# A change to a kernel

A Trainium2 kernel in raw Bass. Each change is traced through the code before it is run; then its result is given, and at the end why.

## The inputs

From the reference program:

~~~python
D_MODEL = 2048
BATCH = 1
SEQ = 256
DEPTH = 1
N_META = 16
EPS = 1e-6
HG_HEADS = 8
HG_KDIM = 128
HG_VDIM = 128
HG_WIDTH_K = HG_HEADS * HG_KDIM
HG_WIDTH_V = HG_HEADS * HG_VDIM
HG_CHUNK = 64
AT_HEADS = 8
AT_HDIM = 128
AT_WIDTH = AT_HEADS * AT_HDIM
IDX_HEADS = 16
IDX_HDIM = 64
IDX_TOPK_MAX = 256
Q_BLOCK = 128
D_FF = 5632
CONV_W = 3
IN_SIZES = (HG_WIDTH_K, HG_WIDTH_K, HG_WIDTH_V, HG_WIDTH_V,
            AT_WIDTH, AT_WIDTH, AT_WIDTH,
            IDX_HEADS * IDX_HDIM, IDX_HDIM, IDX_HEADS,
            D_MODEL, D_MODEL)
D_IN = sum(IN_SIZES)
kernel_name = "hgrn2_dsa_gated_hybrid_block"
_drawn_inputs = setup_inputs
def setup_inputs(seed: int = 0) -> dict:
    key = jax.random.key(seed)
    ks = jax.random.split(key, 20)
    nrm = jax.random.normal
    f32 = jnp.float32
    def gain(k, shape):
        return 1.0 + 0.02 * nrm(k, shape, f32)
    return {
        "x": nrm(ks[0], (BATCH, SEQ, D_MODEL), f32),
        "meta_tokens": nrm(ks[1], (N_META, D_MODEL), f32),
        "attn_norm_w": gain(ks[2], (DEPTH, D_MODEL)),
        "w_in": nrm(ks[3], (DEPTH, D_MODEL, D_IN), f32) * D_MODEL ** -0.5,
        "hgrn_lb_logits": 0.5 * nrm(ks[4], (DEPTH + 1, HG_WIDTH_K), f32),
        "hgrn_norm_w": gain(ks[5], (DEPTH, HG_VDIM)),
        "idx_k_norm_w": gain(ks[6], (DEPTH, IDX_HDIM)),
        "w_branch_hgrn": nrm(ks[7], (DEPTH, HG_WIDTH_V, D_MODEL), f32) * HG_WIDTH_V ** -0.5,
        "w_branch_dsa": nrm(ks[8], (DEPTH, AT_WIDTH, D_MODEL), f32) * AT_WIDTH ** -0.5,
        "w_out": nrm(ks[9], (DEPTH, D_MODEL, D_MODEL), f32) * D_MODEL ** -0.5,
        "ffn_norm_w": gain(ks[10], (DEPTH, D_MODEL)),
        "w_ffn_gate": nrm(ks[11], (DEPTH, D_MODEL, D_FF), f32) * D_MODEL ** -0.5,
        "w_ffn_up": nrm(ks[12], (DEPTH, D_MODEL, D_FF), f32) * D_MODEL ** -0.5,
        "ffn_conv_w": nrm(ks[13], (DEPTH, CONV_W, D_FF), f32) * CONV_W ** -0.5,
        "ffn_conv_b": 0.01 * nrm(ks[14], (DEPTH, D_FF), f32),
        "w_ffn_down": nrm(ks[15], (DEPTH, D_FF, D_MODEL), f32) * D_FF ** -0.5,
        "final_norm_w": gain(ks[16], (D_MODEL,)),
    }
def setup_inputs(seed=0):
    import zlib
    import numpy as np
    out = dict(_drawn_inputs(seed))
    spreads = {}
    factors = {'attn_norm_w': 2.87,
     'hgrn_lb_logits': 2.773,
     'hgrn_norm_w': 6.902,
     'idx_k_norm_w': 3.861,
     'ffn_norm_w': 3.937,
     'ffn_conv_b': 28.5,
     'final_norm_w': 8.42}
    for name, (base, spread) in spreads.items():
        noise = np.random.default_rng([zlib.crc32(name.encode()), seed]).standard_normal(out[name].shape)
        drawn = base * np.exp(spread * noise) if base else spread * noise
        out[name] = __import__('jax').numpy.asarray(drawn.astype(out[name].dtype))
    for name, factor in factors.items():
        out[name] = (out[name] * factor).astype(out[name].dtype)
    return out
~~~

## The kernel

This version passes the check below. Parts that the changes do not touch are left out, as marked.

~~~python
from contextlib import ExitStack
import concourse.bass as bass
from concourse import mybir
F32 = mybir.dt.float32
F32R = mybir.dt.float32r
ACT = mybir.ActivationFunctionType
ALU = mybir.AluOpType
AX = mybir.AxisListType
ds = bass.ds
P = 128
D = 2048
KT = D // P
META, SEQ = 16, 256
T = META + SEQ
T0 = META - 2
TQ = T - T0
HEADS = 8
FF = 5632
FT = FF // P
FH = FT // 2
CH = 16
IDXH = 16
TOPK = 64
EPS = 1e-6
SCALE = float(P) ** -0.5
BIG = 2.0 ** 100
FUTURE = -2.0 ** 126
TAKEN = -2.0 ** 127
KEYS = 64 + IDXH
EARLY = 7
U_KI = 0
U_IQ = U_KI + 2
U_QFI = U_IQ + 8
U_GATE = U_QFI + 24
U_ATT = U_GATE + 32
U_G = U_ATT + 24
U_MERGE = U_G + 8
U_OUT = U_MERGE + 16
U_FF = U_OUT + 16
U_DOWN = U_FF + 2 * FH
U_FF2 = U_DOWN + FH
U_DOWN2 = U_FF2 + 2 * FH
U_END = U_DOWN2 + FH
C_HQ, C_HG, C_AQ, C_IQ, C_IK, C_IW, C_GA, C_GB = 0, 3072, 4096, 7168, 8192, 8256, 8272, 10320
V_ATTN, V_FFN, V_LB0, V_LB1, V_HGN, V_IDXK, V_CB = 0, 16, 32, 40, 48, 49, 50
V_A = 94
V_C0, V_C1, V_B = 0, 44, 88
V_C2, V_C = 0, 44
LEVELS = 8
TURN_AT = (21, 22, 23, 24, 25, 27, 28, 29)
OUTPUT_AT = (22, 23, 24, 25, 27, 28, 29, 30)
END = META + P
ZB = HEADS * T * 4
class Steps:
    def __init__(self, sem):
        self.sem, self.base, self.per, self.i, self.j = sem, 0, 0, None, 0
    def enter(self, i, per):
        self.base, self.i, self.per, self.j = self.base + self.j, i, per, 0
    def leave(self, times):
        assert self.j == self.per, (self.j, self.per)
        self.base, self.i, self.j = self.base + self.per * times, None, 0
    def value(self):
        return self.base + self.j if self.i is None else self.i * self.per + (self.base + self.j)
    def link(self, eng, ins):
        ins.then_inc(self.sem, 1)
        self.j += 1
        eng.wait_ge(self.sem, self.value())
def hybrid_block(nc, x, meta_tokens, attn_norm_w, w_in, hgrn_lb_logits, hgrn_norm_w, idx_k_norm_w,
# ... lines 69 to 71 left out
    with ctx:
        SLAB = 212832
        ctx.enter_context(nc.sbuf_tensor("slab", [P, SLAB // 4], F32))
        ORIGIN = 16512
        def at(name, offset, shape, dt=F32):
            size = 4
            for n in shape[1:]:
                size *= n
            assert offset + size <= SLAB, (name, offset + size)
            return nc.alloc_sbuf_tensor_at(name, shape, dt, offset=ORIGIN + offset, align_bytes=8)
# ... lines 82 to 87 left out
        UA = 98304
# ... lines 89 to 92 left out
        R = [133120 + ZB * j for j in range(9)]
        m_hi = at("m_hi", R[0], [P, KT, TQ], F32R)
        m_lo = at("m_lo", R[0] + 16512, [P, KT, TQ], F32R)
        BIAS = R[8] + 64
        STG = R[8] + 2304
        CON = STG + 4112
# ... lines 99 to 106 left out
        z_q, z_k = z_qf[:, 0:HEADS, :], z_qf[:, HEADS:2 * HEADS, :]
# ... lines 108 to 119 left out
        ki = at("ki", R[7] + 6592, [P, T])
        xs = [at(f"xs{a}", R[5 + a], [P, 2, HEADS, P]) for a in range(2)]
        xq_all = at("xq_all", R[5], [P, HEADS, SEQ])
        k_meta = at("k_meta", R[5] + 8192, [P, HEADS, CH])
# ... lines 124 to 148 left out
        HRES = R[0] + 2 * FH * SEQ * 4
# ... lines 150 to 178 left out
        rstat = at("rstat", CON + 2304, [P, 8])
        iw_tok = at("iw_tok", CON + 2336, [P, 2, IDXH])
        pairs_meta = at("pairs_meta", CON + 2464, [P, HEADS, 2, CH])
        ps = [ctx.enter_context(nc.psum_tensor(f"ps{i}", [P, 512], F32)) for i in range(8)]
        gate_spill = nc.dram_tensor("gate_spill", (P, 2 * KT, TQ), F32).ap()
        h_spill = nc.dram_tensor("h_spill", (SEQ, D), F32).ap()
        def sem(name):
            return ctx.enter_context(nc.semaphore(name))
# ... lines 187 to 206 left out
        key_lo = sem("key_lo")
        meta_turned = sem("meta_turned")
        meta_weighted = sem("meta_weighted")
        meta_rounded = sem("meta_rounded")
        x_sum = sem("x_sum")
        x_rstd = sem("x_rstd")
        x_std = sem("x_std")
        x_diag = sem("x_diag")
        x_spread = sem("x_spread")
        x_rs_ready = sem("x_rs_ready")
        x_turned = sem("x_turned")
        uh_ready = sem("uh_ready")
        ul_ready = sem("ul_ready")
        norm_turned = sem("norm_turned")
        norm_ready = sem("norm_ready")
        vec_turned = sem("vec_turned")
        vec_ready = sem("vec_ready")
        lb_diff = sem("lb_diff")
        lb_exp = sem("lb_exp")
        key_sq = sem("key_sq")
        key_sum = sem("key_sum")
        key_std = sem("key_std")
        key_ready = sem("key_ready")
        iw_ready = sem("iw_ready")
        iq_staged = sem("iq_staged")
        scored = sem("scored")
        relu_done = sem("relu_done")
        score_added = sem("score_added")
        score_masked = sem("score_masked")
        chosen = sem("chosen")
        bias_ready = sem("bias_ready")
        sig_ready = sem("sig_ready")
        forget_ready = sem("forget_ready")
        log_ready = sem("log_ready")
        masks_made = sem("masks_made")
        intra_zeroed = sem("intra_zeroed")
        span_ready = sem("span_ready")
        decay_ready = sem("decay_ready")
        x_made = sem("x_made")
        summed = sem("summed")
        gram_done = sem("gram_done")
        gram_taken = sem("gram_taken")
        top_taken = sem("top_taken")
        diag_done = sem("diag_done")
        diag_taken = sem("diag_taken")
        meta_span = sem("meta_span")
        meta_decay = sem("meta_decay")
        meta_made = sem("meta_made")
        all_decay = sem("all_decay")
        xq_ready = sem("xq_ready")
        meta_done = sem("meta_done")
        pm_done = sem("pm_done")
        meta_taken = sem("meta_taken")
        vm_done = sem("vm_done")
        hv_turned = sem("hv_turned")
        hv_copied = sem("hv_copied")
        o_made = sem("o_made")
        o_out = sem("o_out")
        spilled = [sem("spilled0"), sem("spilled1")]
        qkv_staged = sem("qkv_staged")
        v_turned = sem("v_turned")
        logits = sem("logits")
        v_copied = sem("v_copied")
        max_ready = sem("max_ready")
        exp_done = sem("exp_done")
        p_ready = sem("p_ready")
        p_turned = sem("p_turned")
        p_copied = sem("p_copied")
        pv_done = sem("pv_done")
        ya_hi_ready = sem("ya_hi_ready")
        ya_ready = sem("ya_ready")
        o_sq_ready = sem("o_sq_ready")
        o_sum = sem("o_sum")
# ... lines 280 to 333 left out
        N_PANELS = U_END // 2
        split = (U_DOWN // 2 + FH // 4, U_DOWN2 // 2 + FH // 4)
        loads = [2 if U_MERGE <= 2 * p < U_OUT or p in split else 1 for p in range(N_PANELS)]
        landed_by = [16 * sum(loads[p % 2:p + 1:2]) for p in range(N_PANELS)]
        def x_bank(k):
            return ps[(k % EARLY + 4) % 7]
        def x_part(n):
            if n <= EARLY:
                return n - 1, x_bank(n - 1)[:, 0:P], slice(META, END)
            if n <= 2 * EARLY:
                return n - EARLY - 1, x_bank(n - EARLY - 1)[:, 2 * P:3 * P], slice(END, T)
            return n - EARLY - 1, x_bank(n - EARLY - 1)[:, 0:2 * P], slice(META, T)
        def down_at(j, i):
            q = 4 * (j // 2) + i
            return q // FH, q % FH
        def down_bank(half, chunk, u, t):
            return 4 * ((chunk + half + 1) % 2) + 2 * t + u
        def chunk_cols(c, t, u):
            return h_tok[c][:, t, :].rearrange("p (g u c) -> p u g c", u=2, c=P)[:, u, :, :]
        @block.sync
        def _(sp):
            def vector(tile, row, src, n, done):
                sp.dma_start(vec_rows[row:row + n, tile, :], src.rearrange("a (r c) -> (a r) c", c=P)).then_inc(done, 16)
# ... lines 357 to 364 left out
            def load(p, slot, source):
                sp.wait_ge(lo_ready, 2 * p - 2)
                sp.dma_start(raw[slot][:], source).then_inc(landed[slot], 16)
            def columns(first, count, source, c0):
                with sp.Fori(0, count // 2) as i:
                    for b in range(2):
                        load(2 * i + (first + b), (first + b) % 2, source[:, :, ds(512 * i + (c0 + 256 * b), 256)])
# ... lines 372 to 423 left out
        def _(pool):
# ... lines 425 to 442 left out
            with pool.Fori(1, 4) as i:
                for j in range(2):
                    pool.wait_ge(scored, 4 * i + (2 * j - 2))
                    pool.tensor_copy(iq_st[j][:], iq[:, ds(2 * i + j, 1), 2:TQ].rearrange("p a t -> p (a t)"))\
                        .then_inc(iq_staged, 1)
            pool.wait_ge(score_added, IDXH + 2)
            for t in range(2):
                w = END + P * t
# ... lines 451 to 459 left out
            def keep_where(tile, pattern, base, cm, last=False):
                ins = pool.affine_select(out=tile, in_=tile, compare_op=ALU.is_ge, fill=0.0, base=base,
                                         pattern=pattern, channel_multiplier=cm)
                if last:
                    ins.then_inc(masks_made, 1)
                else:
                    steps.link(pool, ins)
# ... lines 467 to 483 left out
            def stage_head(h):
                for n, t0 in enumerate((T0, 0, 0)):
                    pool.tensor_copy(qkv_st[:, n, t0:T], z_att[:, ds(h + 8 * n, 1), t0:T].rearrange("p a t -> p (a t)"))\
                        .then_inc(qkv_staged, 1)
# ... lines 488 to 497 left out
            def gate_pair(n, slot):
                pool.dma_start(gates[slot][:], gate_spill[:, :, :].rearrange("p (g k) t -> p g k t", g=2)
                               [:, :, n, :]).then_inc(gate_in[slot], 16)
            def scale_gates(slot, count):
                pool.wait_ge(gate_in[slot], count)
                pool.tensor_tensor(gates[slot][:], gates[slot][:],
                                   x_rs[:, T0:T].rearrange("p (a t) -> p a t", a=1).to_broadcast([P, 2, TQ]), ALU.mult)\
                    .then_inc(gate_scaled, 1)
# ... lines 506 to 517 left out
            def x_quad(q):
                for a in range(4):
                    for k in range(4):
                        pool.dma_start(x_sh[q % 2][32 * a:32 * a + 32, k, :].rearrange("j (b i) -> j b i", i=32),
                                       x_blocks[a, :, 4 * q + k, :, :]).then_inc(x_sh_in[q % 2], 16)
            def squares(n, tile, last=False):
                pool.wait_ge(out_free, n + 3)
                src = h_res[:, tile, :].rearrange("p a t -> p (a t)")
                ins = pool.tensor_tensor(h_sq[:], src, src, ALU.mult)
                if last:
                    ins.then_inc(ssq_ready, 1)
                else:
                    steps.link(pool, ins)
                    steps.link(pool, pool.tensor_tensor(ssq[:], ssq[:], h_sq[:], ALU.add))
# ... lines 532 to 558 left out
        def _(pe):
            mm = nc.tensor.matmul
            def products(acc, s, ks, mov_hi, mov_lo, wk=None, first=0, last=KT - 1):
                for k in ks:
                    mm(acc, w_hi[s][:, k, :], mov_hi(k), start=(k == first), stop=False)
                    mm(acc, w_hi[s][:, k, :], mov_lo(k), start=False, stop=False)
                    ins = mm(acc, w_lo[s][:, k, :], mov_hi(k), start=False, stop=(k == last))
                return ins
            def tokens(t0, hi=u_hi, lo=u_lo, end=T):
                return lambda k: hi[:, k, t0:end], lambda k: lo[:, k, t0:end]
            def project(n, s, bank, t0, parts=((0, KT),), between=()):
                pe.wait_ge(lo_ready, n + 1)
                for q, (a, b) in enumerate(parts):
                    ins = products(ps[bank][:, 0:T - t0], s, range(a, b), *tokens(t0))
                    if q == len(parts) - 1:
                        ins.then_inc(projected, 1)
                    if q < len(between):
                        between[q]()
            def warm_up(n):
                for _ in range(n):
                    mm(ps[7][:, 0:P], ones[:], ones[:], start=True, stop=True)
            pe.wait_ge(consts, 4)
            warm_up(3)
# ... lines 582 to 584 left out
            def turn(out, t, k):
                return nc.tensor.transpose(out, x_tok[t][:, P * k:P * k + P], ident[:])
            pe.wait_ge(meta_zeroed, 1)
            pe.wait_ge(x_in[0], 16)
# ... lines 589 to 604 left out
            def turn_rest(k):
                pe.wait_ge(ul_ready, k + 1)
                if k >= 2 * EARLY:
                    turn(x_bank(k)[:, 0:P], 1, k)
                turn(x_bank(k)[:, P:2 * P], 2, k).then_inc(x_turned, 1)
            keys_acc = ps[7][0:KEYS, 0:T]
            def keys_high(k):
                pe.wait_ge(ul_ready, k + EARLY + 1)
                mm(keys_acc, w_hi[0][:, k, 0:KEYS], u_hi[:, k, :], start=(k == 0), stop=False)
                mm(keys_acc, w_hi[0][:, k, 0:KEYS], u_lo[:, k, :], start=False, stop=False)
            def keys_low(k):
                return mm(keys_acc, w_lo[0][:, k, 0:KEYS], u_hi[:, k, :], start=False, stop=(k == KT - 1))
            for k in range(EARLY, EARLY + 4):
                turn_rest(k)
# ... lines 619 to 636 left out
            def turn_vectors():
                pe.wait_ge(vec_in, 16 * 10)
                for n, rows in enumerate((V_A, V_B, V_C)):
                    ins = nc.tensor.transpose(ps[4 + n][:, 0:rows], vec_rows[0:rows, n, :], ident[0:rows, 0:rows])
                ins.then_inc(vec_turned, 1)
            def spread_roots():
                pe.wait_ge(x_diag, 3)
                mm(ps[2][:, 0:T], ones[:], diag[:, P - META:3 * P], start=True, stop=True).then_inc(x_spread, 1)
            def key_squares():
                pe.wait_ge(key_sq, 1)
                pe.wait_ge(vec_ready, 3)
                mm(ps[2][:, 0:T], ones[0:64, :], k_sq[0:64, :], start=True, stop=True)
                mm(ps[3][64:P, 0:T], ident[0:64, 0:64], k_raw[0:64, :], start=True, stop=True)
                for t in range(2):
                    ins = nc.tensor.transpose(ps[6][:, IDXH * t:IDXH * t + IDXH],
                                              k_raw[64:KEYS, META + P * t:META + P * t + P], ident[64:KEYS, 64:KEYS])
                ins.then_inc(key_sum, 1)
# ... lines 654 to 658 left out
            for k in range(8):
                mm(ps[0][:, 0:TQ], w_lo[2][:, k, :], u_hi[:, k, T0:T], start=False, stop=False)
            pe.wait_ge(lo_ready, 3)
            products(ps[0][:, 0:TQ], 2, range(8, KT), *tokens(T0)).then_inc(projected, 1)
            project(3, 3, 1, T0, ((0, 3), (3, 10), (10, KT)), (spread_roots, turn_vectors))
            pe.wait_ge(z_free, 5)
            project(4, 0, 0, T0, ((0, 8), (8, KT)), (key_squares,))
            for n in range(5, 10):
                pe.wait_ge(z_free, n + 1)
                project(n, n % 4, n % 2, T0)
            pe.wait_ge(key_ready, 2)
            def query_forget(i, t0):
                for u in range(4):
                    if u % 2 == 0:
                        pe.wait_ge(iq_staged, 2 * i + (u // 2 + 1))
                        pe.wait_ge(relu_done, 8 * i + (2 * u + 4))
                        for t in range(2):
                            for b in range(2):
                                half = slice(64 * b, 64 * b + 64)
                                ins = mm(ps[2 + 2 * b + t][:, 0:END + P * t], iq_st[u // 2][half, P * t:P * t + P],
                                         ki[half, 0:END + P * t],
                                         start=True, stop=True)
                                if t == 1:
                                    ins.then_inc(scored, 1)
                    n = U_QFI + u
                    pe.wait_ge(z_free, 4 * i + (n + 1))
                    project(4 * i + n, n % 4, n % 2, t0)
            with pe.Fori(0, 2) as i:
                query_forget(i, T0)
            with pe.Fori(2, 4) as i:
                query_forget(i, 0)
            with pe.Fori(0, 2) as i:
                for u in range(4):
                    n = U_QFI + 16 + u
                    pe.wait_ge(z_free, 4 * i + (n + 1))
                    project(4 * i + n, n % 4, n % 2, 0)
            def grams(level):
                pe.wait_ge(x_made, 3 * level + 3)
                if level >= 2:
                    pe.wait_ge(gram_taken, 2 * level - 2)
                for h in range(HEADS):
                    ins = mm(ps[2 + 2 * (level % 2) + h // 4][:, P * (h % 4):P * (h % 4) + P],
                             xs[level % 2][:, 0, h, :], xs[level % 2][:, 1, h, :], start=True, stop=True)
                ins.then_inc(gram_done, 1)
            def diagonal(g):
                pe.wait_ge(diag_taken, 2 * g)
                for a in range(2):
                    for j in range(4):
                        cols = slice(META + P * a, META + P * a + P)
                        ins = mm(ps[6 + a][:, P * j:P * j + P], z_k[:, 4 * g + j, cols], z_q[:, 4 * g + j, cols],
                                 start=True, stop=True)
                ins.then_inc(diag_done, 1)
            def meta_pairs():
                pe.wait_ge(meta_made, 2)
                pe.wait_ge(diag_taken, 4)
                for h in range(HEADS):
                    for t in range(2):
                        ins = mm(ps[6][32 * (h % 4):32 * (h % 4) + CH, 2 * (h // 4) + t:2 * (h // 4) + t + 1],
                                 pairs_meta[:, h, t, :], ones[:, 0:1], start=True, stop=True)
                ins.then_inc(pm_done, 1)
            def meta_grams():
                pe.wait_ge(xq_ready, 1)
                pe.wait_ge(gram_taken, 14)
                pe.wait_ge(top_taken, 2)
                for h in range(HEADS):
                    ins = mm(ps[2 + h // 4][32 * (h % 4):32 * (h % 4) + CH, 0:SEQ], k_meta[:, h, :], xq_all[:, h, :],
                             start=True, stop=True)
                ins.then_inc(meta_done, 1)
            def meta_values():
                pe.wait_ge(diag_taken, 4)
                for h in range(HEADS):
                    ins = mm(ps[7][32 * (h % 4):32 * (h % 4) + CH, P * (h // 4):P * (h // 4) + P], z_v[:, h, 0:META],
                             ident[:], start=True, stop=True)
                ins.then_inc(vm_done, 1)
            def turn_v(h):
                pe.wait_ge(*((hv_copied, h - 1) if h >= 2 else (meta_taken, 4)))
                bank = ps[6 + h % 2]
                for a in range(2):
                    ins = nc.tensor.transpose(bank[:, P * a:P * a + P], z_v[:, h, META + P * a:META + P * a + P], ident[:])
                ins.then_inc(hv_turned, 1)
            def meta_outputs(g):
                pe.wait_ge(meta_taken, 4)
                if g:
                    pe.wait_ge(o_out, 4)
                for j in range(4):
                    rows = slice(32 * j, 32 * j + CH)
                    mm(ps[2 + j][:, 0:TQ], v_meta[rows, g, :], intra_meta[rows, g, :], start=True, stop=False,
                       skip_group_check=True)
            def outputs(h):
                pe.wait_ge(hv_copied, h + 1)
                o, part = ps[2 + h % 4], intra[h // 4]
                mm(o[:, 2:TQ], v_tok[h % 2][:, 0, :], part[:, h % 4, 0::2, :], start=False, stop=False,
                   skip_group_check=True)
                mm(o[:, 2 + P:TQ], v_tok[h % 2][:, 1, :], part[:, h % 4, 1, :], start=False, stop=True,
                   skip_group_check=True).then_inc(o_made, 1)
            def gate_jobs(u):
                jobs = []
                if u < 16 and u % 2:
                    jobs.append((10, lambda: grams(u // 2)))
                if u in (16, 18):
                    jobs.append((4, lambda: diagonal((u - 16) // 2)))
                if u == 18:
                    jobs.append((10, meta_grams))
# ... lines 762 to 764 left out
                if u in TURN_AT:
                    jobs.append((2, lambda: turn_v(TURN_AT.index(u))))
                if u == 22:
                    jobs.append((6, lambda: meta_outputs(0)))
                if u in OUTPUT_AT:
                    jobs.append((10, lambda: outputs(OUTPUT_AT.index(u))))
                if u == 26:
                    jobs.append((12, lambda: meta_outputs(1)))
                return jobs
            def with_jobs(n, t0, jobs):
                cuts = [0] + [k for k, _ in jobs] + [KT]
                project(n, n % 4, n % 2, t0, tuple(zip(cuts, cuts[1:])), [job for _, job in jobs])
# ... lines 777 to 781 left out
            def o_squares(h):
                pe.wait_ge(o_sq_ready, h + 1)
                if h >= 2:
                    pe.wait_ge(o_std, h - 1)
                mm(ps[2 + h % 2][:, 0:TQ], ones[:], o_sq[:, h, :], start=True, stop=True).then_inc(o_sum, 1)
            def head_logits(h):
                pe.wait_ge(qkv_staged, 3 * (h + 1))
                for m, (a, b) in enumerate(((0, P), (P, 2 * P), (2 * P, T))):
                    ins = nc.tensor.transpose(ps[6][0:b - a, P * m:P * m + P], qkv_st[:, 2, a:b], ident[:])
                ins.then_inc(v_turned, 1)
                for t in range(2):
                    mm(ps[4 + t][:, 0:END + P * t], qkv_st[:, 0, META + P * t:META + P * t + P],
                       qkv_st[:, 1, 0:END + P * t], start=True, stop=True)
                mm(ps[4][0:2, T:T + CH], qkv_st[:, 0, T0:META], qkv_st[:, 1, 0:CH],
                   start=True, stop=True).then_inc(logits, 1)
            def attention_jobs(u):
                if u == 23:
                    return [(6, lambda: head_logits(0))]
                return [(8, lambda: o_squares(u // 3))] if u % 3 == 1 else []
            for u in range(24):
                n = U_ATT + u
                if u < 2:
                    pe.wait_ge(gates_free, 32 + u + 1)
                pe.wait_ge(z_free, n - 32 + 1)
                with_jobs(n, T0 if u < 8 else 0, attention_jobs(u))
            for i in range(2):
                for u in range(4):
                    def turn_p(i=i, u=u):
                        pe.wait_ge(p_ready, 4 * i + (u + 1))
                        pe.wait_ge(v_copied, 8 * i + 2 * (u + 1))
                        for t in range(2):
                            nc.tensor.transpose(ps[6][:, P * t:P * t + P], probs[:, t, 0:P], ident[:])
                        nc.tensor.transpose(ps[6][:, 2 * P:3 * P], probs[:, 1, P:2 * P], ident[:])
                        nc.tensor.transpose(ps[6][0:CH, 3 * P:4 * P], probs[:, 0, P:END], ident[:])
                        nc.tensor.transpose(ps[7][0:CH, 0:P], probs[:, 1, 2 * P:T], ident[:])
                        nc.tensor.transpose(ps[7][0:CH, P:P + 2], probs2[:], ident[0:2, 0:2]).then_inc(p_turned, 1)
                    def values(i=i, u=u):
                        pe.wait_ge(o_std, HEADS)
                        pe.wait_ge(p_copied, 8 * i + 2 * (u + 1))
                        pe.wait_ge(ya_ready, 4 * i + (u + 1))
                        mm(ps[2][:, 0:TQ], v_keys[:, 0, :], p_first, start=True, stop=False, skip_group_check=True)
                        mm(ps[2][:, TQ - END:TQ], v_keys[:, 1, :], p_next, start=False, stop=False,
                           skip_group_check=True)
                        mm(ps[2][:, TQ - CH:TQ], v_keys[:, 2, :], p_last, start=False, stop=True,
                           skip_group_check=True).then_inc(pv_done, 1)
                    n = U_G + u
                    pe.wait_ge(z_free, 4 * i + (n - 32 + 1))
# ... lines 829 to 831 left out
            def attention_part(n, u):
                products(ps[2 * (u % 2)][:, 0:TQ], n % 4, range(8, 15), lambda k: ya_hi[:, k - 8, :],
                         lambda k: ya_lo[:, k - 8, :], first=8)
                if n == U_MERGE:
                    pe.wait_ge(ya_ready, 9)
                products(ps[2 * (u % 2)][:, 0:TQ], n % 4, (15,), lambda k: ya_hi[:, k - 8, :],
                         lambda k: ya_lo[:, k - 8, :], first=8)
            def hgrn_part(n, u):
                for k in range(8):
                    if n == U_MERGE:
                        pe.wait_ge(yh_ready, k + 1)
                    ins = products(ps[2 * (u % 2) + 1][:, 0:TQ], n % 4, (k,), lambda k: yh_hi[:, k, :],
                                   lambda k: yh_lo[:, k, :], last=7)
                ins.then_inc(projected, 1)
# ... lines 846 to 878 left out
            for half, (u_ff, u_down) in enumerate(((U_FF, U_DOWN), (U_FF2, U_DOWN2))):
                def gate_up(u, ks, half=half, u_ff=u_ff):
                    t0, cols = (0, TQ) if u < 2 else (2, SEQ)
                    ins = products(ps[4 * half + u][:, 0:cols], (u_ff + u) % 4, ks, *tokens(t0, u2_hi, u2_lo, TQ))
                    if ks[-1] == KT - 1:
                        ins.then_inc(projected, 1)
                if half == 0:
# ... lines 886 to 890 left out
                    pe.wait_ge(ssq_ready, 2)
                    mm(ps[4][:, 0:TQ], ones[:], h_sq[:], start=False, stop=True).then_inc(ssq_sum, 1)
                    gate_up(0, range(8, 15))
                    pe.wait_ge(u2l_ready, 16)
# ... lines 895 to 905 left out
                def down(j, t, half=half, u_down=u_down):
                    s = (u_down + j) % 4
                    for i in range(4):
                        c, f = down_at(j, i)
                        acc = ps[down_bank(half, c, j % 2, t)][:]
                        rows = slice(P * t, P * t + P)
                        mm(acc, hid_hi[:, f, rows], down_hi[s][:, i, :], start=(f == 0), stop=False,
                           skip_group_check=True)
                        mm(acc, hid_lo[:, f, rows], down_hi[s][:, i, :], start=False, stop=False, skip_group_check=True)
                        ins = mm(acc, hid_hi[:, f, rows], down_lo[s][:, i, :], start=False, stop=(f == FH - 1),
                                 skip_group_check=True)
                    return ins
# ... lines 918 to 920 left out
                for j in range(tail):
                    pe.wait_ge(lo_ready, u_down + j + 1)
                    if j <= FH // 2:
                        c, f = down_at(j, 3)
                        pe.wait_ge(hidl_ready, FH * half + (f + 1 if c == 0 else FH))
                    if down_at(j, 3)[0] == 1 and down_at(j, 0)[0] == 0:
                        pe.wait_ge(ff_taken, 2 * FH * (half + 1) + 4)
# ... lines 928 to 937 left out
        def _(act):
            activation = nc.scalar.activation
            def settle():
                act.wait_ge(consts, 4)
            def round_unit(n, m, landed_at):
                if m > 3:
                    act.wait_ge(projected, n - 3)
                if m % 2 == 0:
                    act.wait_ge(landed[(m // 2) % 2], landed_at)
                activation(w_hi[m % 4][:], raw[(m // 2) % 2][:, :, P * (m % 2):P * (m % 2) + P], ACT.Copy)\
                    .then_inc(hi_ready, 1)
            def ahead(n):
                if n + 3 < U_END:
                    round_unit(n + 3, n + 3, landed_by[(n + 3) // 2])
            def pace(n0, per, times):
                out = []
                for u in range(per):
                    units = [n0 + 3 + u + per * t for t in range(times)]
                    if units[-1] >= U_END:
                        return None
                    at = [landed_by[m // 2] for m in units]
                    grows = {b - a for a, b in zip(at, at[1:])}
                    if len(grows) > 1:
                        return None
                    out.append(grows.pop())
                return out
# ... lines 964 to 977 left out
            activation(spare[:, 0:1], eps[:], ACT.Sqrt).then_inc(gates_free, 2)
            activation(spare[:, 1:2], eps[:], ACT.Copy).then_inc(relu_done, 4)
            act.wait_ge(z_free, 2)
            act.wait_ge(meta_zeroed, 1)
# ... lines 982 to 984 left out
            def round_x(n):
                k, part, toks = x_part(n)
                act.wait_ge(x_turned, n)
                activation(u_hi[:, k, toks], part, ACT.Copy, scale=vec_a[:, V_ATTN + k:V_ATTN + k + 1])\
                    .then_inc(uh_ready, 1)
            def round_keys(half):
                activation(w_hi[0][:, half, 0:KEYS], raw[0][:, half, 0:KEYS], ACT.Copy)\
                    .then_inc(*((key_hi, 1) if half.start == 0 else (hi_ready, 2)))
            for n in range(1, EARLY + 1):
                round_x(n)
# ... lines 995 to 1022 left out
            def score_unit(i, u, split):
                act.wait_ge(scored, 4 * i + (u + 1))
                act.wait_ge(score_added, 4 * i + (u + 1))
                for t in range(2):
                    w = END + P * t
                    activation(relu[u % 2][t][:, 0:w], ps[2 + 2 * (u % 2) + t][:, 0:w], ACT.Relu).then_inc(relu_done, 1)
                split()
            loop(U_QFI, 4, 4, score_unit)
            for u in range(8):
                n = U_QFI + 16 + u
                ahead(n)
                if u == 1:
                    act.wait_ge(z_free, U_QFI + 16 + 2)
                    activation(sig[:], z_k[:], ACT.Sigmoid).then_inc(sig_ready, 1)
                    activation(k_sig[:], z_k[:], ACT.Sigmoid, scale=-1.0).then_inc(sig_ready, 1)
                if u == 2:
                    activation(z_q[:, :, T0:T], z_q[:, :, T0:T], ACT.Silu).then_inc(sig_ready, 1)
                if u == 5:
                    act.wait_ge(sig_ready, 3)
# ... lines 1042 to 1044 left out
            def level_decays(level):
                m, x = 1 << level, xs[level % 2]
                act.wait_ge(span_ready, 2 * level + 2)
                activation(x[:, 0, :, :], x[:, 0, :, :], ACT.Exp).then_inc(decay_ready, 1)
                if level < 7:
                    act.wait_ge(summed, level)
                    src = logs[:, :, META:T].rearrange("p h (n two m) -> p h n two m", two=2, m=m)[:, :, :, 1, :]
                    dst = x[:, 1, :, :].rearrange("p h (n m) -> p h n m", m=m)
                else:
                    act.wait_ge(summed, level)
                    src, dst = logs[:, :, END:T], x[:, 1, :, :]
                activation(dst, src, ACT.Exp).then_inc(decay_ready, 1)
            def copy_v(h):
                act.wait_ge(hv_turned, h + 1)
                if h >= 2:
                    act.wait_ge(o_made, h - 1)
                activation(v_tok[h % 2][:], ps[6 + h % 2][:, 0:2 * P].rearrange("p (a b) -> p a b", a=2),
                           ACT.Copy).then_inc(hv_copied, 1)
            def take_o(h):
                act.wait_ge(o_made, h + 1)
                activation(z_v[:, h, T0:T], ps[2 + h % 4][:, 0:TQ], ACT.Copy).then_inc(o_out, 1)
# ... lines 1066 to 1145 left out
            def gate_sigmoid(n):
                act.wait_ge(gate_scaled, n + 1)
                activation(gates[n % 4][:], gates[n % 4][:], ACT.Sigmoid).then_inc(gate_sig, 1)
# ... lines 1149 to 1158 left out
            def store_turned(u):
                act.wait_ge(h_turned, u + 1)
                for a in range(4):
                    act.dma_start(h_blocks[a, :, u, :, :],
                                  h_sh[u % 4][32 * a:32 * a + 32, :].rearrange("j (b i) -> j b i", i=32))\
                        .then_inc(h_out[u % 4], 16)
# ... lines 1165 to 1174 left out
            def squares(c, u, ts=(0, 1)):
                for t in ts:
                    n = 8 + (2 * u + t if c == 0 else 4 + 2 * t + u) + 1
                    act.wait_ge(down_added, n)
                    if n > 10:
                        act.wait_ge(f_sq_ready, n - 10)
                    activation(f_scr[n % 2][:].rearrange("p (g c) -> p g c", c=P), chunk_cols(c, t, u), ACT.Square,
                               accum_out=f_acc[:, t, 2 * c + u:2 * c + u + 1]).then_inc(f_sq_ready, 1)
            for half, (u_ff, u_down) in enumerate(((U_FF, U_DOWN), (U_FF2, U_DOWN2))):
                def ff_unit(i, u, split, half=half):
                    split()
                    if u < 2:
                        act.wait_ge(ff_taken, 4 * i + (2 * FH * half + u + 5))
                        activation(conv[u][:], conv[u][:], ACT.Silu).then_inc(silu_ready, 1)
                    else:
                        a = u - 2
                        act.wait_ge(ff_taken, 4 * i + (2 * FH * half + u + 5))
                        settle()
                        activation(hid_hi[:, ds(2 * i + a, 1), :].rearrange("p a t -> p (a t)"), conv[a][:], ACT.Copy)\
                            .then_inc(hidh_ready, 1)
# ... lines 1195 to 1213 left out
        def _(dve):
# ... lines 1215 to 1217 left out
            def rest(n, m):
                dve.wait_ge(hi_ready, n + 1)
                v.tensor_tensor(w_lo[m % 4][:], raw[(m // 2) % 2][:, :, P * (m % 2):P * (m % 2) + P],
                                w_hi[m % 4][:].bitcast(F32), ALU.subtract).then_inc(lo_ready, 1)
            def ahead(n, m):
                if isinstance(n, int) and n + 3 >= U_END:
                    return
                rest(n + 3, m + 3)
# ... lines 1226 to 1239 left out
            def rest_x(n):
                k, part, toks = x_part(n)
                dve.wait_ge(uh_ready, n)
                v.scalar_tensor_tensor(u_lo[:, k, toks], part, vec_a[:, V_ATTN + k:V_ATTN + k + 1],
                                       u_hi[:, k, toks].bitcast(F32), ALU.mult, ALU.subtract).then_inc(ul_ready, 1)
# ... lines 1245 to 1274 left out
            def take_iq(n):
                dve.wait_ge(projected, n + 1)
                v.tensor_tensor(iq[:, n - U_IQ, :], ps[n % 2][:, 0:TQ], x_rs[:, T0:T], ALU.mult).then_inc(z_free, 1)
# ... lines 1278 to 1294 left out
            dve.wait_ge(key_std, 1)
            v.tensor_scalar(iw_tok[:].rearrange("p a b -> p (a b)"), ps[6][:, 0:2 * IDXH],
                            (IDXH ** -0.5) * (64 ** -0.5), None, ALU.mult).then_inc(key_ready, 1)
            link(v.reciprocal(k_rs[:], k_rs[:]))
            v.scalar_tensor_tensor(ki[0:64, :], k_raw[0:64, :], vec_a[0:64, V_IDXK:V_IDXK + 1], k_rs[0:64, :],
# ... lines 1300 to 1309 left out
            def add_score(i, t0):
                for u in range(4):
                    m = U_QFI + u
                    dve.wait_ge(relu_done, 8 * i + (2 * u + 2 + 4))
                    dve.wait_ge(score_added, 4 * i + (u + 2))
                    for t in range(2):
                        w = END + P * t
                        ins = v.scalar_tensor_tensor(score[t][:, 0:w], relu[u % 2][t][:, 0:w],
                                                     iw_tok[:, t, ds(4 * i + u, 1)], score[t][:, 0:w], ALU.mult, ALU.add)
                    ins.then_inc(score_added, 1)
                    ahead(4 * i + m, m)
                    dve.wait_ge(projected, 4 * i + (m + 1))
                    v.tensor_tensor(z_qf[:, ds(4 * i + u, 1), t0:T].rearrange("p a t -> p (a t)"),
                                    ps[m % 2][:, 0:T - t0], x_rs[:, t0:T], ALU.mult).then_inc(z_free, 1)
            with dve.Fori(0, 2) as i:
                add_score(i, T0)
            with dve.Fori(2, 4) as i:
                add_score(i, 0)
            def top_keys(t, rounds):
                row = score[t][:, 0:END + P * t]
                for r in range(rounds):
                    link(v.max(top8[:], row))
                    link(v.match_replace(row, top8[:], row, TAKEN))
            for u in range(8):
                m = U_QFI + 16 + u
                if u == 0:
                    dve.wait_ge(score_masked, 2)
                if u < 4:
                    top_keys(u // 2, 4)
                    if u % 2:
                        t = u // 2
                        w = END + P * t
                        link(v.tensor_scalar(bias[:, t, 0:w], score[t][:, 0:w], TAKEN, BIG, ALU.is_equal, ALU.mult))
                        v.tensor_scalar(bias[:, t, 0:w], bias[:, t, 0:w], -BIG, None, ALU.add).then_inc(chosen, 1)
                if u in (4, 5):
                    dve.wait_ge(sig_ready, 2)
                    for h in range(4 * u - 16, 4 * u - 12):
                        v.tensor_scalar(z_k[:, h, 0:END], k_sig[:, h, 0:END], lb[:, 3, h:h + 1], None, ALU.mult)
                        v.tensor_scalar(z_k[:, h, T - 1:END - 1:-1], k_sig[:, h, END:T], lb[:, 3, h:h + 1], None,
                                        ALU.mult).then_inc(forget_ready, 1)
                ahead(m, m)
                dve.wait_ge(projected, m + 1)
                v.tensor_tensor(z_v[:, u, 0:END], ps[m % 2][:, 0:END], x_rs[:, 0:END], ALU.mult)
                v.tensor_tensor(z_v[:, u, T - 1:END - 1:-1], ps[m % 2][:, END:T], x_rs[:, END:T], ALU.mult)\
                    .then_inc(z_free, 1)
            def halves(tile, m):
                return tile.rearrange("p h (n two m) -> p h n two m", two=2, m=m)
            def spans(level):
                m, x = 1 << level, xs[level % 2]
                if level >= 2:
                    dve.wait_ge(gram_done, level - 1)
                dve.wait_ge(summed, level)
                if level < 7:
                    for a, out in ((0, x[:, 0, :, :]), (1, x[:, 0, :, ::-1])):
                        c = halves(logs[:, :, META + P * a:META + P * a + P], m)
                        v.tensor_tensor(halves(out, m)[:, :, :, 0, :],
                                        c[:, :, :, 0, m - 1:m].to_broadcast([P, HEADS, 64 // m, m]), c[:, :, :, 0, :],
                                        ALU.subtract).then_inc(span_ready, 1)
                else:
                    v.tensor_tensor(x[:, 0, :, :], logs[:, :, END - 1:END].to_broadcast([P, HEADS, P]),
                                    logs[:, :, META:END], ALU.subtract).then_inc(span_ready, 2)
            def weigh(level):
                m, x = 1 << level, xs[level % 2]
                dve.wait_ge(decay_ready, 2 * level + 2)
                if level < 7:
                    for a in range(2):
                        xk = halves(x[:, 0, :, :], m)[:, :, :, a, :]
                        v.tensor_tensor(xk, xk, halves(z_k[:, :, META + P * a:META + P * a + P], m)[:, :, :, a, :],
                                        ALU.mult).then_inc(x_made, 1)
                    xq = x[:, 1, :, :].rearrange("p h (n m) -> p h n m", m=m)
                    v.tensor_tensor(xq, xq, halves(z_q[:, :, META:T], m)[:, :, :, 1, :], ALU.mult).then_inc(x_made, 1)
                else:
                    v.tensor_tensor(x[:, 0, :, :], x[:, 0, :, :], z_k[:, :, META:END], ALU.mult).then_inc(x_made, 2)
                    v.tensor_tensor(x[:, 1, :, :], x[:, 1, :, :], z_q[:, :, END:T], ALU.mult).then_inc(x_made, 1)
            def sum_up(level):
                m = 1 << level
                c = halves(logs[:] if level < 4 else logs[:, :, META:T], m)
                n = (T if level < 4 else SEQ) // (2 * m)
                v.tensor_tensor(c[:, :, :, 1, :], c[:, :, :, 1, :],
                                c[:, :, :, 0, m - 1:m].to_broadcast([P, HEADS, n, m]), ALU.add).then_inc(summed, 1)
            def take_level(level):
                m = 1 << level
                dve.wait_ge(gram_done, level + 1)
                if level == 0:
                    dve.wait_ge(masks_made, 8)
                for g in range(2):
                    dve.wait_ge(gram_taken, 2 * level - 1 + g) if level else dve.wait_ge(intra_zeroed, 2)
                    v.copy_predicated(halves(intra[g][:, :, 0:2, :].rearrange("p h a t -> p h (a t)"), m)[:, :, :, 1, :],
                                      masks[:, level:level + 1, :].bitcast(mybir.dt.int32)
                                      .rearrange("p a (n m) -> p a n m", m=m).to_broadcast([P, 4, P // m, m]),
                                      ps[2 + 2 * (level % 2) + g][:].rearrange("p (h n m) -> p h n m", h=4, m=m))\
                        .then_inc(gram_taken, 1)
            def take_diagonal(g):
                dve.wait_ge(diag_done, g + 1)
                dve.wait_ge(gram_taken, 14)
                for a, mask in ((0, ident), (1, anti)):
                    v.copy_predicated(intra[g][:, :, a, :],
                                      mask[:].bitcast(mybir.dt.int32).rearrange("p (a t) -> p a t", a=1)
                                      .to_broadcast([P, 4, P]),
                                      ps[6 + a][:].rearrange("p (h t) -> p h t", h=4)).then_inc(diag_taken, 1)
            dve.wait_ge(sig_ready, 3)
            dve.wait_ge(log_ready, HEADS)
            for u in range(32):
# ... lines 1413 to 1424 left out
                if u == 11:
                    dve.wait_ge(meta_decay, 3)
                    v.tensor_tensor(k_meta[:], k_meta[:], z_k[:, :, 0:META], ALU.mult).then_inc(meta_made, 1)
                    for t in range(2):
                        w = CH - 1 + t
                        p = pairs_meta[:, :, t, 0:w]
                        link(v.tensor_tensor(p, p, z_k[:, :, 0:w], ALU.mult))
                        link(v.tensor_tensor(p, p, z_q[:, :, w - 1:w].to_broadcast([P, HEADS, w]), ALU.mult))
                    v.tensor_copy(spare[:, 4:5], spare[:, 3:4]).then_inc(meta_made, 1)
                ahead(m, m)
# ... lines 1435 to 1439 left out
                if u == 16:
                    dve.wait_ge(all_decay, 1)
                    v.tensor_tensor(xq_all[:], xq_all[:], z_q[:, :, META:T], ALU.mult).then_inc(xq_ready, 1)
                if u in (17, 19):
                    take_diagonal((u - 17) // 2)
            def mask_logits(h):
                dve.wait_ge(logits, h + 1)
                for t in range(2):
                    w = END + P * t
                    v.scalar_tensor_tensor(probs[:, t, 0:w], ps[4 + t][:, 0:w], SCALE, bias[:, t, 0:w],
                                           ALU.mult, ALU.add)
                link(v.scalar_tensor_tensor(probs2[:], ps[4][0:2, T:T + CH], SCALE, bias2[:], ALU.mult, ALU.add))
                for t in range(2):
                    v.tensor_reduce(stat[:, t:t + 1], probs[:, t, 0:END + P * t], AX.X, ALU.max)
                link(v.tensor_reduce(stat[0:2, 2:3], probs2[:], AX.X, ALU.max))
                v.tensor_scalar(stat[:, 0:3], stat[:, 0:3], -1.0, None, ALU.mult).then_inc(max_ready, 1)
            dve.wait_ge(o_made, HEADS)
            for u in range(24):
                m, h = U_ATT + u, u // 3
                ahead(m, m)
                t0 = T0 if u < 8 else 0
                if u == 23:
                    dve.wait_ge(bias_ready, 2)
# ... lines 1463 to 1541 left out
                    def low(a):
                        dve.wait_ge(hidh_ready, 2 * i + (FH * half + a + 1))
                        j = ds(2 * i + a, 1)
                        v.tensor_tensor(hid_lo[:, j, :].rearrange("p a t -> p (a t)"), conv[a][:],
                                        hid_hi[:, j, :].rearrange("p a t -> p (a t)").bitcast(F32), ALU.subtract)\
                            .then_inc(hidl_ready, 1)
# ... lines 1548 to 1576 left out
                def add(c, u, t, half=half):
                    h = chunk_cols(c, t, u)
                    bank = ps[down_bank(half, c, u, t)][:].rearrange("p (g c) -> p g c", c=P)
                    v.tensor_tensor(h, bank, h, ALU.add).then_inc(down_added, 1)
# ... lines 1581 to 1610 left out
_INS = ['x', 'meta_tokens', 'attn_norm_w', 'w_in', 'hgrn_lb_logits', 'hgrn_norm_w', 'idx_k_norm_w',
        'w_branch_hgrn', 'w_branch_dsa', 'w_out', 'ffn_norm_w', 'w_ffn_gate', 'w_ffn_up',
        'ffn_conv_w', 'ffn_conv_b', 'w_ffn_down', 'final_norm_w']
def kernel(**inputs):
# ... lines 1615 to 1619 left out
    for name in _INS:
        a = np.ascontiguousarray(inputs[name])
        arrays[f"in_{name}_dram"] = a
        args.append(nc.dram_tensor(f"in_{name}_dram", a.shape, mybir.dt.from_np(a.dtype), kind="ExternalInput").ap())
    args.append(nc.dram_tensor("out_0_dram", (1, SEQ, D), F32, kind="ExternalOutput").ap())
# ... lines 1625 to 1628 left out
~~~

## The check

Each version is built for the chip and then run in the instruction-level simulator with its race detector on. The run must end, and the outputs must be finite and agree with the reference within bounds. A version can fail by a data race, a semaphore race, a deadlock, NaN or inf, wrong values, a read of memory that it has not written, or a refusal by the build. The simulator fills memory that was never written with NaN and refuses most reads of bytes that still belong to an earlier tile.

## Change 1, to the kernel above

~~~diff
--- before.py
+++ after.py
@@ -692,21 +692,35 @@
                     n = U_QFI + 16 + u
                     pe.wait_ge(z_free, 4 * i + (n + 1))
                     project(4 * i + n, n % 4, n % 2, 0)
+            def seen_by(level):
+                if level == 7:
+                    return [(slice(0, P), lambda t: t)]
+                if level == 6:
+                    return [(slice(64 * j, 64 * j + 64), lambda t, j=j: t[:, 64 * j:64 * j + 64]) for j in range(2)]
+                if level == 5:
+                    return [(slice(32 * j, 32 * j + 32), lambda t, q=q: t[:, 32 * q:32 * q + 32])
+                            for j, q in enumerate((0, 3, 1, 2))]
+                return [(slice(32 * j, 32 * j + 32),
+                         lambda t, j=j: t.rearrange("p (b c) -> p b c", c=16)[:, j:8 - j:7 - 2 * j, :]) for j in range(4)]
             def grams(level):
                 pe.wait_ge(x_made, 3 * level + 3)
                 if level >= 2:
                     pe.wait_ge(gram_taken, 2 * level - 2)
                 for h in range(HEADS):
-                    ins = mm(ps[2 + 2 * (level % 2) + h // 4][:, P * (h % 4):P * (h % 4) + P],
-                             xs[level % 2][:, 0, h, :], xs[level % 2][:, 1, h, :], start=True, stop=True)
+                    out = ps[2 + 2 * (level % 2) + h // 4][:, P * (h % 4):P * (h % 4) + P]
+                    for rows, cols in seen_by(level):
+                        ins = mm(cols(out[rows, :]), xs[level % 2][:, 0, h, rows], cols(xs[level % 2][:, 1, h, :]),
+                                 start=True, stop=True)
                 ins.then_inc(gram_done, 1)
             def diagonal(g):
                 pe.wait_ge(diag_taken, 2 * g)
                 for a in range(2):
                     for j in range(4):
-                        cols = slice(META + P * a, META + P * a + P)
-                        ins = mm(ps[6 + a][:, P * j:P * j + P], z_k[:, 4 * g + j, cols], z_q[:, 4 * g + j, cols],
-                                 start=True, stop=True)
+                        for i in range(4):
+                            q = 3 - i if a else i
+                            keys, queries = (slice(META + P * a + 32 * b, META + P * a + 32 * b + 32) for b in (i, q))
+                            ins = mm(ps[6 + a][32 * i:32 * i + 32, P * j + 32 * q:P * j + 32 * q + 32],
+                                     z_k[:, 4 * g + j, keys], z_q[:, 4 * g + j, queries], start=True, stop=True)
                 ins.then_inc(diag_done, 1)
             def meta_pairs():
                 pe.wait_ge(meta_made, 2)
~~~

### Trace

1. The diff, in order.
 - New `seen_by(level)`: Python only. It returns pairs of a key-row slice and a column selector.
 - `grams(level)`: one 128x128 product per head becomes one (level 7), two (level 6) or four (levels 0 to 5) smaller products. It touches banks 2, 3 (even levels) and 4, 5 (odd levels), `xs[level % 2]`, `x_made`, `gram_taken` and `gram_done`.
 - `diagonal(g)`: one 128x128 product per (a, j) becomes four 32x32 products, in banks 6 and 7, with `z_k`, `z_q`, `diag_taken` and `diag_done`.

2. Which entries does a level need? In `spans` and `weigh`, `x[:, 0]` holds tile 0's key p where bit `level` of p is 0. Where the bit is 1 it holds tile 1's key 127-p, because `out` is `x[:, 0, :, ::-1]` and `z_k` of tile 1 is stored by `T - 1:END - 1:-1`. `x[:, 1]` holds odd-half queries packed: column c belongs to tile c//64, block n = (c%64)//m. Natural keys n·2m to n·2m+m-1 are needed, mirrored for tile 1.

3. Level 6, m=64. Columns 0–63 need keys 0–63. Columns 64–127 need natural 0–63, rows 64–127. The code pairs rows 64j with columns 64j. They match.

4. Level 5, m=32. Columns 0–31 need rows 0–31; 32–63 need rows 64–95; 64–95 (natural 0–31) need rows 96–127; 96–127 (natural 64–95) need rows 32–63. By row quadrant that is column block 0, 3, 1, 2, exactly `enumerate((0, 3, 1, 2))`.

5. Levels 0 to 4. Since 2m ≤ 32, a block never leaves a row quadrant. Sixteen packed queries cover 32 tokens, so tile 0's quadrant j uses 16-column block j. Tile 1's block 4+n uses quadrant 3-n, so quadrant j uses block 7-j. The slice `j:8 - j:7 - 2 * j` gives, for j=0, 0:8:7 → 0, 7; j=1, 1:7:5 → 1, 6; j=2, 2:6:3 → 2, 5; j=3, 3:5:1 → 3, 4. All four are right. A stop that the step does not reach evenly already occurs in `part[:, h % 4, 0::2, :]`, on an axis that reaches a=2. Level 7 keeps the full product.

6. Diagonal. For a=0, `ident` selects p=t, so row quadrant i meets query quadrant i. For a=1, keys are mirrored and queries natural, so the match is t=127-p: quadrant i meets 3-i, as `q = 3 - i if a else i` gives. For a=1, i=0: keys at META+128..+159, queries at META+224..+255, output rows 0–31, columns P·j+96..+127. The selected anti-diagonal lies inside.

7. Are the operands legal? Outputs start at partitions 0, 32, 64 or 96 with 32 rows, or 0 or 64 with 64 rows. Stationary is [128, 32] or [128, 64], moving [128, 2, 16], [128, 32] or [128, 64]. Output and moving shapes agree, because the same `cols` is applied to both. Each output stays in one bank: head h%4=3 ends at column 511. The strided output steps elements, not partitions. Per the Trainium skill's PSUM page this costs speed at most. Contraction stays at all 128 partitions, so no row tiles differ.

8. Does `start=True` on several pieces destroy sums? The PSUM page says the first matmul of a group clears written-bits over bank × written quadrants and leaves data alone. Each piece is a complete one-matmul group with no later accumulation, so earlier pieces keep their values.

9. Semaphores. `ins` ends as the last piece of head 7, or of a=1, j=3, i=3, and carries the one increment. TensorE completes matmuls in program order, as the TensorE page states, so `gram_done` still covers every piece. The waits `x_made` 3·level+3, `gram_taken` 2·level-2 and `diag_taken` 2·g are unchanged, so counts and bank reuse stay as they were. No engine other than TensorE gains or loses an instruction.

10. What about entries no longer written? `take_level` still reads `ps[2 + 2 * (level % 2) + g][:]`, all 512 columns and 128 rows, through `copy_predicated`. At level 0, row quadrant 0 of a head receives only column blocks 0 and 7; the other 96 columns keep older contents. In banks 2 to 5 printed earlier writers reach column 383 (`x_bank`, up to 3P), and `scored` at most 271. Columns 384–511 may be unwritten, hence NaN. Bank 7's printed earlier writers are `warm_up` (0:P) and `keys_acc` (0:T on 80 rows), so columns 272 and above may also be NaN at `take_diagonal`. Some setup lines are left out, so this cannot be settled fully.

11. Can that NaN reach `intra`? A predicated copy leaves the destination where the mask is zero. `intra` was cleared beforehand, as the wait `intra_zeroed, 2` shows. The masks' construction is partly left out, but the old full products held meaningless cross-block values at exactly these positions. Those copied into `intra` would enter `outputs` as wrong contributions, so the masks must be zero there. The NaN is read and discarded, not multiplied. The remaining risk is a simulator that objects to the mere read; the known mechanism is a NaN fill that shows by spreading.

12. Later readers. `meta_values` writes bank 7 on rows 32j to 32j+15, columns 0–255, and `meta_grams` banks 2, 3 on the same row pattern. Their takers are left out, but `meta_outputs` uses only `rows = slice(32 * j, 32 * j + CH)`, which are written in full. Stale rows between are not contracted.

13. Python scoping: `j=j` and `q=q` bind at definition; the generator over `(i, q)` is unpacked at once inside the loop. Nothing binds late.

14. Weighing: geometry, groups and counts all close. The riskiest access is the full-bank predicated read over entries no longer written, closed by `copy_predicated` with masks that select only written entries. The forecast is a pass, with that read as the main doubt.

Verdict before the run: it passes the check (chance of passing: 66 in 100).

### Result

The version read memory that it had not written, or went out of bounds.

~~~text
RuntimeError: Attempt to read data for psum tensor ps4 (id: 5) accessed memory that's partially uninitialized
~~~

## Trying a fix

Step 10 found this. The message's `ps4` is likely level 1's bank for heads 0 to 3; id 5 is only its tensor id. Step 11's masks govern stores, not reads. Finite writes are needed; banks 5, 6 and 7 share the slip, while `ps2` and `ps3` evidently passed.

~~~diff
--- before.py
+++ after.py
@@ -580,4 +580,7 @@
             pe.wait_ge(consts, 4)
             warm_up(3)
+            for bank in ps[4:]:
+                for j in range(4):
+                    mm(bank[:, P * j:P * j + P], ones[:], ones[:], start=True, stop=True)
             pe.wait_ge(norm_in, 16)
             nc.tensor.transpose(ps[6][:, 0:KT], vec_rows[0:KT, 0, :], ident[0:KT, 0:KT]).then_inc(norm_turned, 1)
~~~

Four 128-column products give all 512 columns and 128 rows of banks 4 to 7 finite contents before any printed reader. A later `start=True` clears bits, not data, so partial writes leave them readable. No semaphore count or SBUF space changes, and later TensorE writes follow in queue order. The doubt is a mask in left-out lines that selects an entry outside the pieces, which would give wrong values. Chance of passing: 85 in 100.

The patched version passed the check.

The pass confirms that the added products suffice, not that each bank needs them; banks 5 to 7 were never named. That `ps2` and `ps3` "evidently passed" rests on left-out lines that call `take_level`; the patch does not write those two banks, so its pass shows that their reads are not refused. The patch quiets the check: it changes entries that the masks discard, and the values that the masks let into `intra` stay the same (not run on a chip). It keeps all of the change and adds sixteen products at the start.

## Why change 1 failed

The check lists a read of memory that was not written as a failure of its own, so a mask that discards the value is no defence. Before the change, four 128-column products on all rows filled `ps4`. With `seen_by(1)`, head 3 leaves 96 of its 128 columns unwritten in each row quadrant, and the printed earlier writers of `ps4` end at column 383, just before head 3's columns. The message names the bank, not the level. A chip would likely be unharmed.

The trace in hindsight. Step 10 reached the place. Step 11 then dismissed it: "The NaN is read and discarded, not multiplied", with the simulator's objection left as a mere remaining risk. Step 14 called it closed by the masks. The stated check already lists such a read apart from NaN, so step 11's claim that the fill shows only by spreading was assumed.

Step 10's doubt about bank 7 in `take_diagonal` marks a possible second site of the same kind, which left-out lines keep open; the patched version fills banks 6 and 7 as well. The geometry of steps 3 to 6 and the counts of step 9 stand.

To carry over. When a change shrinks what matmuls write into a PSUM bank, compare the columns and rows written so far, earlier writers included, with the full extent that each later reader names, a `copy_predicated` source included. A mask that discards the value does not remove the read of unwritten memory that this check refuses.
